# A change to a kernel

A Trainium2 kernel in raw Bass. Each change is traced through the code before it is run; then its result is given, and at the end why.

## The inputs

From the reference program:

~~~python
D_MODEL = 1024
BATCH = 1
SEQ = 256
DEPTH = 1
MEM_LEN = 256
HEAD_DIM = 64
LRU_WIDTH = D_MODEL // 2
LRU_BLOCKS = 8
LRU_BLOCK_W = LRU_WIDTH // LRU_BLOCKS
CONV_W = 4
LRU_C = 8.0
MOBA_HEADS = 4
MOBA_WIDTH = MOBA_HEADS * HEAD_DIM
MOBA_BLOCK = 256
MOBA_TOPK = 3
Q_CHUNK = 128
MEM_HEADS = 4
MEM_WIDTH = MEM_HEADS * HEAD_DIM
MIX_WIDTH = LRU_WIDTH + MOBA_WIDTH + MEM_WIDTH
IN_WIDTH = 2 * LRU_WIDTH + 3 * MOBA_WIDTH + MEM_WIDTH
D_FF = ((8 * D_MODEL // 3 + 127) // 128) * 128
NORM_EPS = 1e-6
DEPTH_2 = 2
CONV_DIM = 512
CONV_WIDTH = 3
NSA_HEADS = 8
NSA_GROUPS = 2
HEADS_PER_GROUP = NSA_HEADS // NSA_GROUPS
ROT_DIM = HEAD_DIM // 4
ROPE_THETA = 500000.0
CMP_BLOCK = 32
CMP_STRIDE = 16
CMP_HIDDEN = 256
SLC_BLOCK = 64
N_SELECT = 16
WINDOW = 512
MEM_HEAD_DIM = 128
D_FF_2 = 2816
Q_BLOCK = 128
EPS = 1e-6
NEG = -1e30
BIG = 1e30
MIX_IN = 3 * CONV_DIM + NSA_HEADS * HEAD_DIM + 6 * NSA_GROUPS * HEAD_DIM + 3 * NSA_HEADS + MEM_HEADS * MEM_HEAD_DIM + 3 * D_MODEL
def setup_inputs(seed=0):
    out = dict(first_inputs(seed))
    for name, value in second_inputs(seed + 1).items():
        if name != "x":
            out[name + "_2"] = value
    return out
def setup_inputs(seed=0):
    import zlib
    import numpy as np
    out = dict(_drawn_inputs(seed))
    spreads = {}
    factors = {'ffn1_norm': 3.093,
     'mix_norm': 3.153,
     'mem_norm': 8.0,
     'lru_a_b': 55.08,
     'lru_x_b': 46.236,
     'moba_q_norm': 8.0,
     'moba_k_norm': 8.0,
     'mem_q_norm': 8.0,
     'mem_k_norm': 8.0,
     'ffn2_norm': 10.843,
     'mem_norm_2': 39.869,
     'cmp_pos_k_2': 64.0,
     'cmp_k_b1_2': 200.0,
     'cmp_v_b1_2': 200.0,
     'lru_conv_b': 4.967,
     'ffn1_norm_pre_2': 38.467,
     'ffn1_norm_post_2': 55.275,
     'mix_norm_post_2': 30.786,
     'cmp_pos_v_2': 8.0,
     'cmp_k_w1_2': 8.0,
     'cmp_k_w2_2': 8.0,
     'cmp_v_w1_2': 8.0,
     'cmp_v_w2_2': 8.0,
     'w_branch_nsa_2': 6.361,
     'ffn2_norm_pre_2': 44.349,
     'ffn2_norm_post_2': 64.0,
     'conv_w_2': 4.635,
     'w_branch_conv_2': 4.719}
    for name, (base, spread) in spreads.items():
        noise = np.random.default_rng([zlib.crc32(name.encode()), seed]).standard_normal(out[name].shape)
        drawn = base * np.exp(spread * noise) if base else spread * noise
        out[name] = __import__('jax').numpy.asarray(drawn.astype(out[name].dtype))
    for name, factor in factors.items():
        out[name] = (out[name] * factor).astype(out[name].dtype)
    return out
~~~

## The kernel

This version passes the check below. Parts that the changes do not touch are left out, as marked.

~~~python
from contextlib import ExitStack
import numpy as np
import concourse.bass as bass
from concourse import mybir
F32 = mybir.dt.float32
F32R = mybir.dt.float32r
I32 = mybir.dt.int32
ALU = mybir.AluOpType
ACT = mybir.ActivationFunctionType
AX_X = mybir.AxisListType.X
P = 128
T = 256
TT = T // P
D = 1024
KD = D // P
D_FF = 2816
LAYERS = 2
# ... lines 18 to 22 left out
HD = 64
# ... lines 24 to 30 left out
CMP_HIDDEN = 256
CMP_PAIRS = CMP_BLOCK // 2
GROUPS = 2
# ... lines 34 to 39 left out
UNIT = 2048
RING = 3
CHUNK = 256
CHUNKS = D_FF // CHUNK
FFN_UNITS = 3 * CHUNKS
# ... lines 45 to 48 left out
B1_UNITS = B1_FFN2 + FFN_UNITS
L_FFN1 = 0
L_MEM = L_FFN1 + FFN_UNITS
L_CONV = L_MEM + 4
L_KV, L_Q, L_KVS, L_QMEM, L_STEPS = L_CONV + 6, L_CONV + 7, L_CONV + 9, L_CONV + 11, L_CONV + 13
L_MERGE = [L_STEPS + k for k in (0, 3, 6, 7)] + [L_STEPS + k for k in range(8, 16)]
L_CMP = (L_STEPS + 1, L_STEPS + 4)
L_EXACT = [n + half for n in L_CMP for half in range(2)]
L_BR = L_STEPS + 16
L_OUT = L_BR + 6
# ... lines 59 to 64 stand in the diff
F_MERGE = [21, 24, 29, 32] + list(range(34, 42))
F_CMP, F_HID, F_ROT, F_KCVC, F_FILLS = (22, 27), (26, 31), (23, 25, 28, 30), 33, 42
assert F1_FILLS % 3 == 0 and F_FILLS % 3 == 0
S1_GATE, S1_SMALL = 0, 8
S1_HEADS = {"q": 4, "k": 5, "mem_k": 6, "mem_q": 7}
S_GATE, S_GATE_T, S_PLAIN, S_ROT, S_HID, S_KCVC, S_SMALL = 0, 1, 2, (4, 5, 7, 8), (6, 9), 10, 11
# ... lines 71 to 76 stand in the diff
CONV_STEP = 3
CONV_FREE = 8
def merge_parts(p):
# ... lines 80 to 82 left out
    first = 4 + 2 * t
# ... lines 84 to 87 left out
    at = 0
# ... lines 89 to 100 left out
class Section:
    def __init__(self, layer=None):
        self.layer = layer
    def at(self, first, per_layer, k):
        return k if self.layer is None else self.layer * per_layer + (first + k)
    def unit(self, n):
# ... lines 107 to 114 stand in the diff
        return self.at(F1_FILLS, F_FILLS, f)
def wait(eng, sem, value):
    if not isinstance(value, int) or value > 0:
        eng.wait_ge(sem, value)
class Steps:
    def __init__(self, eng, sem, first, per_layer):
        self.eng, self.sem, self.totals = eng, sem, (first, per_layer)
    def enter(self, sec):
        self.sec, self.n = sec, 0
# ... lines 124 to 134 left out
class Job:
    def __init__(self, q, k, v, bias, scale, keys, causal, m, row, tile, first, last, factor=None):
        self.q, self.k, self.v, self.bias, self.scale = q, k, v, bias, scale
        self.keys, self.causal, self.m, self.row = keys, causal, m, row
        self.tile, self.first, self.last, self.factor = tile, first, last, factor
# ... lines 140 to 150 left out
    def pt_width(self):
        return T * self.key_tiles - sum(self.span(kt) for kt in range(self.key_tiles))
def build(nc, stream, b1_params, l_params, post_in, x_in, xT_in, mem1_in, mem1T_in, mem2_in, mem2T_in, pos_in, const_in, alibi_in, out):
    with ExitStack() as ctx:
        plan = {"at": -(-nc.sbuf_base // 64) * 64}
        def room(size):
            start = plan["at"]
            plan["at"] += -(-size // 32) * 32
            assert plan["at"] <= nc.sbuf_usable_end, plan["at"]
            return start
        def place(name, shape, start, dtype=F32):
            return nc.alloc_sbuf_tensor_at(name, shape, dtype, offset=start).ap()
        def new(name, shape, dtype=F32):
            return place(name, shape, room(4 * int(np.prod(shape[1:]))), dtype)
        raw = new("raw", [P, RING, UNIT])
# ... lines 166 to 172 stand in the diff
        heads1 = place("heads1", [P, TT, 16, HD], r_scaled)
        rot = place("rot", [P, TT, 16, HD], r_scaled)
        params = new("params", [P, max(B1P_N, LP_N)])
        plan["at"] = X_AT
        xT_hi = new("xT_hi", [P, KD, T], F32R)
        xT_lo = new("xT_lo", [P, KD, T], F32R)
        post = new("post", [P, D])
        r_memk = room(4096)
        memkT = place("memkT", [P, 4, T], r_memk)
        lru_y = place("lru_y", [P, LRU_TILES, T], r_memk)
        memv = new("memv", [P, TT, 512])
        r_big = room(24576)
# ... lines 185 to 237 left out
        hid = [new(f"hid{c}", [P, 2, GROUPS * N_CMP]) for c in range(2)]
        kcT = new("kcT", [P, GROUPS * N_CMP])
        vc = new("vc", [P, GROUPS, HD])
        gates = new("gates", [P, TT, GATES])
        pos_i = new("pos_i", [P, TT], I32)
        angle = new("angle", [P, 6, TT * ROT])
        trig = new("trig", [P, 2, TT, ROT])
        sums = new("sums", [P, 32])
        var = new("var", [P, 32])
        rstd = new("rstd", [P, 32])
        ysums = new("ysums", [P, 2 * TT])
        neg_half = new("neg_half", [P, 32])
        minus_one = new("minus_one", [P, LRU_TILES])
        norm_eps = new("norm_eps", [P, TT])
        half_rstd = new("half_rstd", [P, TT])
        norm_row = new("norm_row", [P, T])
        row_scale = new("row_scale", [P, TT])
        mem_row = new("mem_row", [P, T])
        soft = new("soft", [P, 2, 3, TT])
        passed = new("passed", [P, LAYERS * len(L_EXACT)])
        lam_t = new("lam_t", [P, 7, LRU_TILES])
        def cst(name):
            at, n = CONST[name]
            return const[:, at:at + n]
        def b1p(name):
            at, n = B1P[name]
# ... lines 264 to 271 left out
            return ctx.enter_context(nc.psum_tensor(name, [P, 4, 512], F32))
        acc = psum("acc")
        work = psum("work")
# ... lines 275 to 280 stand in the diff
        sq_ready, pow_asked, pow_ready = sem("sq_ready"), sem("pow_asked"), sem("pow_ready")
        xs_ready, xT_ready = sem("xs_ready"), sem("xT_ready")
        xhi_ready, xlo_ready = sem("xhi_ready"), sem("xlo_ready")
# ... lines 284 to 298 left out
        values_done, tile_hi, tile_lo = sem("values_done"), sem("tile_hi"), sem("tile_lo")
# ... lines 300 to 388 left out
        def sums_ready(eng, sec, r, n, i, c):
            if i == 0:
                eng.wait_ge(sum0_ready, sec.at(3, 3, r + 1))
            elif c == 1:
                eng.wait_ge(unit_used, sec.unit(n + 1))
            elif r == 1:
                eng.wait_ge(unit_used, sec.unit(n))
            else:
                eng.wait_ge(sum1_ready, sec.at(2, 2, r // 2 + 1))
        def exact(sec, n):
            return sec.layer is not None and n in L_EXACT
# ... lines 400 to 413 left out
        def first_part(tile, h):
            return tile[:, UNIT // 2 * h:UNIT // 2 * (h + 1)]
        def turned_bank(r, k=0):
            return acc[:, r, :] if k == 2 else (work[:, 2, :], work[:, 3, :], acc[:, 0, :], acc[:, 1, :])[r]
        def x_gain(sec, k):
            return (b1p if sec.layer is None else lp)("g_x")[:, KD * (k - k // 2):KD * (k - k // 2) + KD]
# ... lines 420 to 424 left out
        def _(sp):
            def load(n, trip=0):
# ... lines 427 to 435 stand in the diff
                sp.dma_start(first_part(raw[:, 0, :], h), first_part(stream[0], h)).then_inc((first_landed, landed[0])[h], 16)
            load(1)
            for i in range(TT):
                sp.dma_start(x[:, i, :], x_in[P * i:P * i + P, :]).then_inc(x_loaded[i], 16)
            load(2)
            sp.dma_start(params[:, KD * 3:B1P_N], b1_params[:, KD * 3:B1P_N]).then_inc(params_loaded, 16)
# ... lines 442 to 454 stand in the diff
                    sp.wait_ge(x_ready, 12 * (1 + LAYERS) - 3 + 2 * i + c)
                    sp.dma_start(out[P * i:P * i + P, cols(c)], x[:, i, cols(c)]).then_inc(stored, 16)
            sp.wait_ge(stored, 64)
        @block.gpsimd
        def _(pool):
# ... lines 460 to 496 left out
            for layer in range(LAYERS):
                for k, place in enumerate([both] + mem_norm + [post_norm[0], x_norm[0], post_norm[1], x_norm[1]] + post_norm + [both] + post_norm):
                    root(Section(layer), k, place)
        @block.scalar
# ... lines 501 to 510 stand in the diff
                    act.wait_ge(unit_used, sec.unit(n - RING + 1))
                    act.wait_ge(landed[s], sec.landed(n))
                nc.scalar.activation(hi[:, s, begin:end], raw[:, s, begin:end], ACT.Copy).then_inc(hi_ready if end == UNIT else hi_piece, 1)
            def load_post(sec, r):
                act.dma_start(post, post_in[bass.ds(sec.layer * 3 + r, 1)].to_broadcast([P, D])).then_inc(post_loaded, 16)
            def x_squares(sec, r, i):
                for c in range(2):
                    if sec.layer is None and r == -1:
# ... lines 519 to 547 left out
            def first_split_high(h):
                act.wait_ge((first_landed, landed[0])[h], 16)
# ... lines 550 to 553 left out
                if h == 1:
                    ins.then_inc(hi_ready, 1)
            def mem_row_out(sec):
                act.wait_ge(spread_turned, mem_row_at(sec))
                nc.scalar.activation(mem_row, work[:, 3, 0:T], ACT.Copy, scale=ROOT_D).then_inc(row_ready, 1)
            def row_out(sec, k):
                act.wait_ge(spread_turned, row_at(sec, k))
                nc.scalar.activation(norm_row, work[:, 2, 0:T], ACT.Copy, scale=ROOT_D).then_inc(row_ready, 1)
# ... lines 562 to 566 left out
            def ffn(sec, u0, k, begin=None, mem_gain=None, more=True, middle=None):
# ... lines 568 to 571 left out
                def high_h(j, n, trip=0):
                    act.wait_ge(h_ready, c0 + j + 1)
                    if n is not None:
                        act.wait_ge(unit_used, sec.unit(n + 1) + trip * RING)
                    nc.scalar.activation(hT_hi.rearrange("p f t -> p (f t)"), h_sb, ACT.Copy).then_inc(hThi_ready, 1)
                def tile_silu_out(i):
# ... lines 578 to 580 left out
                    else:
                        act.wait_ge(unit_used, sec.unit(u0 + 2))
# ... lines 583 to 591 left out
                else:
# ... lines 593 to 598 left out
                    nc.scalar.activation(hT_hi.rearrange("p f t -> p (f t)"), work[:, 3, :], ACT.Copy).then_inc(hThi_ready, 1)
# ... lines 600 to 627 left out
                nc.scalar.activation(hT_last[0].rearrange("p f t -> p (f t)"), h_sb, ACT.Copy).then_inc(hThi_ready, 1)
# ... lines 629 to 638 left out
            def by_unit(sec, f, n, trip=0):
                act.wait_ge(unit_used, sec.unit(n + 1) + trip * RING)
# ... lines 641 to 649 left out
            def copy_out(bank, dst, func=ACT.Copy):
                nc.scalar.activation(dst, bank, func).then_inc(evac_done, 1)
# ... lines 652 to 659 left out
            def copy_pT(sec, n, job):
                act.wait_ge(pT_ready, sec.at(*JOBS, n + 1))
                if probs(sec, n) is probT:
                    wait(act, values_done, sec.at(*PAIRS, n // 2))
                r, w = job.rows(0), job.pt_width()
                nc.scalar.activation(probs(sec, n)[0:r, n % 2, 0:w], score_bank(n)[0:r, 0:w], ACT.Copy).then_inc(pT_copied, 1)
            def high_tile(sec, n, job):
                if job.tile_done:
                    act.wait_ge(values_done, sec.at(*PAIRS, n // 2 + 1))
                    nc.scalar.activation(tile_dst(sec, job.tile)[0], tile_bank(sec, job.tile), ACT.Copy).then_inc(tile_hi, 1)
# ... lines 670 to 706 left out
            for w in range(2):
                bank = by_unit(sec, F1_LRU_X + w, B1_LRU_X + w)
                nc.scalar.activation(lru_in[:, 2 * w:2 * w + 2, CONV_W - 1:], bank.rearrange("p (c t) -> p c t", c=2),
                                     ACT.Copy).then_inc(evac_done, 1)
# ... lines 711 to 715 left out
            for w in range(4):
                bank = by_small(sec, F1_GATE + w, S1_GATE + w)
                dst, bias = (lru_r, b1p("a_b")) if w < 2 else (lru_i, b1p("x_b"))
# ... lines 719 to 722 left out
            def head_out(name):
                kind = HEADS[name]
# ... lines 725 to 740 left out
            for i in range(TT):
                bank = by_rows(sec, F1_VC, B1_VC + 1, i, 2)
                nc.scalar.activation(v_sb[:, i, :, :].rearrange("p s n -> p (s n)"), bank[:, 0:T], ACT.Copy)
                nc.scalar.activation(heads1[:, i, 8:12, :].rearrange("p h d -> p (h d)"), bank[:, T:2 * T],
                                     ACT.Copy).then_inc(evac_done, 1)
# ... lines 746 to 768 left out
            for c in range(0, LRU_TILES, 2):
                act.wait_ge(lruy_ready, c // 2 + 1)
                nc.scalar.activation(mix_hi[:, c:c + 2, :], lru_y[:, c:c + 2, :], ACT.Copy).then_inc(lruhi_ready, 1)
# ... lines 772 to 785 left out
            for layer in range(LAYERS):
# ... lines 787 to 813 left out
                for c in range(2):
                    for g in range(GROUPS):
                        part = bank[HD * g:HD * g + HD, T * c:T * c + T]
# ... lines 817 to 831 left out
                for i in range(TT):
                    bank = by_rows(sec, F_KVS, L_KVS + 1, i, 2).rearrange("p (s kv g d) -> p s kv g d", s=2, kv=2, g=GROUPS)
                    dst = rot[:, i, 8:16, :].rearrange("p (s g u) d -> p s g u d", s=2, g=GROUPS)
                    for u in range(2):
                        nc.scalar.activation(dst[:, :, :, u, :], bank[:, :, 0, :, :], ACT.Copy)
                    nc.scalar.activation(v_sb[:, i, :, :].rearrange("p s (g d) -> p s g d", g=GROUPS),
                                         bank[:, :, 1, :, :], ACT.Copy).then_inc(evac_done, 1)
# ... lines 839 to 847 left out
                def step_work(kind, k):
                    if kind == "merge":
                        split_high(sec, L_MERGE[k] + 2)
                        if k < 2:
                            split_high(sec, L_CMP[k] + 2)
                        merge_out(k)
                    elif kind == "cmp":
                        split_high(sec, L_CMP[k] + 3)
                        copy_out(by_unit(sec, F_CMP[k], L_CMP[k] + 1)[:, 0:CMP_HIDDEN], cmp_rows[k])
                    elif kind == "hid":
                        bank = by_small(sec, F_HID[k], S_HID[k])
                        for t in range(2):
                            ins = nc.scalar.activation(hid[k][:, t, :], bank[:, GROUPS * N_CMP * t:GROUPS * N_CMP * (t + 1)],
                                                       ACT.Gelu_apprx_tanh, bias=lp(("k_b1", "v_b1")[k])[:, t:t + 1])
                        ins.then_inc(evac_done, 1)
                    elif kind == "rot":
                        copy_out(by_small(sec, F_ROT[k], S_ROT[k]), pair(headT, k))
                    else:
                        bank = by_small(sec, F_KCVC, S_KCVC)
                        nc.scalar.activation(kcT, bank[:, 0:GROUPS * N_CMP], ACT.Copy)
                        copy_out(bank[0:N_CMP, T:T + GROUPS * HD], vc[0:N_CMP, :, :].rearrange("p g d -> p (g d)"))
                def sigmoid(b):
                    g = merge[:, KD * T * b:KD * T * (b + 1)]
                    nc.scalar.activation(g, g, ACT.Sigmoid).then_inc(gate_ready, 1)
# ... lines 872 to 880 stand in the diff
                        if end == 2 * KD:
                            if w == CONV_FREE:
                                act.wait_ge(convlo_ready, layer + 1)
                            merge_out(w)
                    if p == CONV_STEP:
                        nc.scalar.activation(br_hi[0], conv_y, ACT.Copy).then_inc(convhi_ready, 1)
# ... lines 887 to 902 left out
                for c in range(4):
                    act.wait_ge(merged_ready, layer * 4 + c + 1)
                    nc.scalar.activation(pair(merged_hi, c), pair(merged, c), ACT.Copy).then_inc(mhi_ready, 1)
# ... lines 906 to 916 left out
                ffn(sec, L_FFN2, 1, more=layer + 1 < LAYERS)
                post_sums(sec, 2, L_UNITS - 1, 0)
                if layer + 1 < LAYERS:
                    act.wait_ge(params_loaded, 16 * (3 + layer))
                    tile_x_high(Section(layer + 1), 0, 0)
                post_sums(sec, 2, L_UNITS - 1, 1)
                if layer + 1 < LAYERS:
                    split_high(sec, L_UNITS + 1)
        @block.vector
        def _(dve):
# ... lines 927 to 942 stand in the diff
                if end == UNIT:
                    ins.then_inc(lo_ready, 1)
# ... lines 945 to 973 left out
            def first_split_low(h):
                dve.wait_ge((first_hi, hi_ready)[h], 2 - h)
                nc.vector.tensor_tensor(first_part(lo[:, 0, :], h), first_part(raw[:, 0, :], h), first_part(hi[:, 0, :], h).bitcast(F32),
                                        ALU.subtract).then_inc((first_lo, lo_ready)[h], 1)
# ... lines 978 to 1010 left out
            def ffn(sec, u0, k, begin=None, mem_gain=None, more=True, middle=None):
                c0 = sec.at(2 * CHUNKS, 2 * CHUNKS, k * CHUNKS)
                def scaled_a(j, n, trip=0):
                    dve.wait_ge(unit_used, sec.unit(n + 1) + trip * RING)
                    wait(dve, h_ready, c0 + j)
                    nc.vector.tensor_tensor(silu_a.rearrange("p (c t) -> p c t", c=2), work[:, 0, :].rearrange("p (c t) -> p c t", c=2),
                                            norm_row.unsqueeze(1).to_broadcast([P, 2, T]), ALU.mult).then_inc(first_read, 1)
                def gated(j, n, trip=0):
                    dve.wait_ge(silu_ready, c0 + j + 1)
                    dve.wait_ge(unit_used, sec.unit(n + 1) + trip * RING)
                    wait(dve, hTlo_ready, c0 + j)
                    nc.vector.tensor_tensor(h_sb, silu_a, work[:, 1, :], ALU.mult).then_inc(h_ready, 1)
                def low_h(j, high, low):
                    dve.wait_ge(hThi_ready, c0 + j + 1)
                    nc.vector.tensor_tensor(low.rearrange("p f t -> p (f t)"), h_sb,
                                            high.rearrange("p f t -> p (f t)").bitcast(F32), ALU.subtract).then_inc(hTlo_ready, 1)
# ... lines 1027 to 1038 left out
                else:
# ... lines 1040 to 1045 left out
                    nc.vector.tensor_tensor(hT_lo.rearrange("p f t -> p (f t)"), work[:, 3, :],
                                            hT_hi.rearrange("p f t -> p (f t)").bitcast(F32), ALU.subtract).then_inc(hTlo_ready, 1)
# ... lines 1048 to 1123 left out
            def low_tile(sec, job):
                if job.tile_done:
                    dve.wait_ge(tile_hi, sec.at(*TILES, job.tile + 1))
                    high, low = tile_dst(sec, job.tile)
                    nc.vector.tensor_tensor(low, tile_bank(sec, job.tile), high.bitcast(F32), ALU.subtract).then_inc(tile_lo, 1)
# ... lines 1129 to 1154 left out
            def head_roots(first, n, scratch=squares):
                for i in range(TT):
                    part, square = heads1[:, i, first:first + n, :], scratch[:, i, 0:n, :]
# ... lines 1158 to 1164 left out
            def head_scaled(p, first, n):
                root_ready(sec, p)
                for i in range(TT):
                    part = heads1[:, i, first:first + n, :]
# ... lines 1169 to 1172 left out
            for half in range(2):
                split_low(sec, B1_LRU_X + half + 3)
                dve.wait_ge(evac_done, F1_LRU_X + half + 1)
# ... lines 1176 to 1251 left out
            for c in range(0, LRU_TILES, 2):
                dve.wait_ge(lruhi_ready, c // 2 + 1)
                nc.vector.tensor_tensor(mix_lo[:, c:c + 2, :], lru_y[:, c:c + 2, :], mix_hi[:, c:c + 2, :].bitcast(F32),
                                        ALU.subtract).then_inc(lrulo_ready, 1)
# ... lines 1256 to 1284 left out
            for layer in range(LAYERS):
# ... lines 1286 to 1321 left out
                for c, name in enumerate(("pos_k", "pos_v")):
                    nc.vector.memset(cmp_x[c][:, :, GROUPS * N_CMP:COLS], 0.0)
                    for g in range(GROUPS):
                        base = cmp_src[c][:, g, :]
# ... lines 1326 to 1349 left out
                def step_work(kind, k):
                    if kind == "merge":
                        split_low(sec, L_MERGE[k] + 2)
                    elif kind == "cmp":
                        split_low(sec, L_CMP[k] + 3)
                def merge_low(p):
                    for w, begin, end in merge_parts(p):
                        low_piece(sec, L_MERGE[w] + 2, P * begin, P * end, w - 4 + 1)
                jobs = jobs_of(sec)
                step_work("merge", 0)
                for p in range(len(jobs) // 2):
                    if p < 2:
# ... lines 1362 to 1373 stand in the diff
                        dve.wait_ge(convhi_ready, layer + 1)
                        nc.vector.tensor_tensor(br_lo[0], conv_y, br_hi[0].bitcast(F32), ALU.subtract).then_inc(convlo_ready, 1)
# ... lines 1376 to 1379 left out
                def merged_low(c):
                    dve.wait_ge(mhi_ready, layer * 4 + c + 1)
                    c2 = slice(2 * c, 2 * c + 2)
                    nc.vector.tensor_tensor(merged_lo[:, c2, :], merged[:, c2, :], merged_hi[:, c2, :].bitcast(F32),
                                            ALU.subtract).then_inc(mlo_ready, 1)
                for w in range(6):
                    split_low(sec, L_BR + w + 2)
                    b, half = w // 2, w % 2
# ... lines 1388 to 1394 left out
                    for k in range(2):
                        if k == 0:
                            dve.wait_ge(br_half, layer * 6 + w + 1)
                        else:
                            dve.wait_ge(unit_used, sec.unit(L_BR + w + 1))
# ... lines 1400 to 1432 left out
        def _(pe):
# ... lines 1434 to 1437 left out
            def parts_ready(sec, n, trip=0):
                pe.wait_ge(lo_ready, sec.unit(n + 1) + trip * RING)
            def rows_half(sec, n, half, i, dst, a_hi, a_lo, first=0, ready=None):
                s = sec.slot(n)
                for q in range(4):
# ... lines 1443 to 1445 left out
                    last = product(dst, a_hi[:, kt, P * i:P * i + P], a_lo[:, kt, P * i:P * i + P],
                                   hi[:, s, 512 * q:512 * q + 512], lo[:, s, 512 * q:512 * q + 512],
                                   half == first and q == 0, half != first and q == 3)
                return last
            def bank_free(sec, f, trip=0):
                wait(pe, evac_done, sec.fill(f - 2) + trip * 3)
            def rows_unit(sec, n, f, half, a=(xT_hi, xT_lo)):
                parts_ready(sec, n + half)
                for i in range(TT):
                    if half == 0:
                        bank_free(sec, f + i)
                    last = rows_half(sec, n + half, half, i, work[:, (f + i) % 3, :], *a)
                    if half == 1 and i == 0:
                        last.then_inc(row_first, 1)
                last.then_inc(unit_used, 1)
            def rows(sec, n, f, a=(xT_hi, xT_lo)):
# ... lines 1462 to 1468 stand in the diff
                    last = product(bank[:, T * c:T * c + T], hi[:, s, w], lo[:, s, w], a[0][:, kt, :], a[1][:, kt, :],
                                   kt == 0, kt == KD - 1)
                return last
# ... lines 1472 to 1476 left out
            def first_chunk(sec, n):
                def part_products(part, turn, kts):
                    s = sec.slot(n + part)
                    w, a = ((hi, xT_hi), (hi, xT_lo), (lo, xT_hi))[turn]
# ... lines 1481 to 1493 left out
                for h in range(2):
                    pe.wait_ge(xhi_ready, 2 * h + 2)
                    for c in range(2):
                        if h == 0:
                            pe.wait_ge(first_hi, c + 1)
                        elif c == 0:
                            pe.wait_ge(hi_ready, 1)
# ... lines 1501 to 1503 left out
                        first_products(h, 1, c)
                    pe.wait_ge((first_lo, lo_ready)[h], 1)
# ... lines 1506 to 1512 stand in the diff
                parts_ready(sec, n + 1)
                part_products(1, 2, range(KD)).then_inc(unit_used, 1)
            def token_chunk(sec, n, k):
                e = entry(sec, k)
                def tile_products(i, half, turn, ready=None):
                    s = sec.slot(n + half)
                    a, w = ((xT_hi, hi), (xT_lo, hi), (xT_hi, lo))[turn]
                    for q in range(4):
                        if ready is not None and q % 2 == 0:
                            pe.wait_ge(ready, tile_step(sec, k, i, 2 * half + q // 2))
# ... lines 1523 to 1535 stand in the diff
                parts_ready(sec, n + 1)
                tile_products(0, 1, 2).then_inc(tile_in, 1)
                for half in range(2):
                    tile_products(1, half, 0, tile_high)
                    tile_products(1, half, 1, tile_low)
                    tile_products(1, half, 2).then_inc(unit_used, 1)
# ... lines 1542 to 1550 left out
            def channels(sec, n, f, trip=0, a=(xT_hi, xT_lo), begin=0, end=2 * KD):
# ... lines 1552 to 1555 left out
                if end == 2 * KD:
                    last.then_inc(unit_used, 1)
# ... lines 1558 to 1589 left out
            def ffn(sec, u0, k, mem=False, following=None):
                c0 = sec.at(2 * CHUNKS, 2 * CHUNKS, k * CHUNKS)
                def chunk_in(n, j, trip):
                    for part in range(2):
                        pe.wait_ge((first_read, h_ready)[part], c0 + j)
                        parts_ready(sec, n + part, trip)
                        channel_steps(sec, work[:, part, :], n + part, (xT_hi, xT_lo)).then_inc(unit_used, 1)
                def out_tile(n, i, h, first=False, final=False, between=None):
                    s = sec.slot(n)
                    for c in range(2):
                        for f in range(2):
# ... lines 1601 to 1603 left out
                            last = product(acc[:, 2 * i + c, :], h[0][:, f, P * i:P * i + P], h[1][:, f, P * i:P * i + P],
                                           hi[:, s, w], lo[:, s, w], first and f == 0, final and f == 1)
# ... lines 1606 to 1608 left out
                def chunk_out(n, j, trip, first=False):
                    pe.wait_ge(hTlo_ready, c0 + j + 1)
                    parts_ready(sec, n, trip)
                    for i in range(TT):
                        last = out_tile(n, i, (hT_hi, hT_lo), first)
                    last.then_inc(unit_used, 1)
                def second_chunk_in(n, between=None):
                    for part in range(2):
                        if between and part == 1:
# ... lines 1618 to 1624 stand in the diff
                            w, a = ((hi, xT_hi), (hi, xT_lo), (lo, xT_hi))[turn]
                            for c in range(2):
                                for kt in range(KD):
                                    at = P * (KD * c + kt)
                                    last = nc.tensor.matmul(work[:, part, T * c:T * c + T], w[:, s, at:at + P], a[:, kt, :],
                                                            start=(turn, c, kt) == (0, 0, 0), stop=(turn, c, kt) == (2, 1, KD - 1))
                        last.then_inc(unit_used, 1)
                if sec.layer is None and k == 0:
# ... lines 1633 to 1656 left out
                out_tile(before, 1, (hT_hi, hT_lo)).then_inc(unit_used, 1)
                out_tile(last_unit, 1, hT_last, final=True, between=following).then_inc(unit_used, 1)
            def output(sec, n, a, ready, following, first=0):
# ... lines 1660 to 1662 left out
                for c in range(2):
# ... lines 1664 to 1666 left out
                    last.then_inc(unit_used, 1)
                parts_ready(sec, n + 2)
                for i in range(TT):
                    for c in range(2):
# ... lines 1671 to 1676 left out
                        elif i == 1:
                            last.then_inc(unit_used, 1)
# ... lines 1679 to 1703 left out
            def values(sec, p, jobs):
# ... lines 1705 to 1707 left out
                if jobs[a].first and jobs[a].tile >= banks:
                    pe.wait_ge(tile_lo, sec.at(*TILES, jobs[a].tile + 1 - banks))
# ... lines 1710 to 1737 left out
            def head_turn(name):
                kind = HEADS[name]
# ... lines 1740 to 1752 left out
            vc_half(1).then_inc(unit_used, 1)
# ... lines 1754 to 1756 left out
            for p in range(len(jobs) // 2):
                g, q = divmod(p, 2)
                channels(sec, B1_LRU_G + g, F1_LRU_G[g], begin=8 * q, end=8 * q + 8)
# ... lines 1760 to 1767 left out
                    if p + 1 == 2:
                        pe.wait_ge(evac_done, F1_MEMQ + 1)
                    scores(sec, p + 1, jobs)
# ... lines 1771 to 1776 stand in the diff
                elif kt < LRU_TILES and kt % 2 == 0:
                    pe.wait_ge(lrulo_ready, kt // 2 + 1)
            output(sec, B1_OUT, (mix_hi, mix_lo), mixed_ready, lambda: tile_turns(sec, 3, 0, range(4)), first=1)
            ffn(sec, B1_FFN2, 1, following=lambda: tile_turns(Section(0), 0, 0, range(4)))
            for layer in range(LAYERS):
# ... lines 1782 to 1788 left out
                with pe.Fori(0, 2) as trip:
# ... lines 1790 to 1816 left out
                channels(sec, L_QMEM + 1, F_QMEM[1])
                def compressed(c):
                    pe.wait_ge(cmpx_ready, layer * 2 + c + 1)
# ... lines 1820 to 1830 stand in the diff
                    n = GROUPS * N_CMP
                    for t in range(2):
                        last = nc.tensor.matmul(work[:, F_HID[c] % 3, n * t:n * t + n], cmp_rows[c][:, P * t:P * t + P], cst("stack")[:, 0:n],
# ... lines 1834 to 1848 left out
                def step_work(kind, k):
                    if kind == "merge":
                        channels(sec, L_MERGE[k], F_MERGE[k])
                    elif kind == "cmp":
                        compressed(k)
                    elif kind == "hid":
                        hidden(k)
                    elif kind == "rot":
                        pe.wait_ge(rot_ready, layer + 1)
                        if k % 2:
                            bank_free(sec, F_HID[k // 2])
                        transposes(sec, F_ROT[k], lambda c, i: rot[:, i, 4 * k + 2 * c:4 * k + 2 * c + 2, :].rearrange("p h d -> p (h d)"))
                    else:
                        compressed_out()
# ... lines 1863 to 1880 left out
                def branch(w):
# ... lines 1882 to 1894 left out
                    last.then_inc(unit_used, 1)
# ... lines 1896 to 1902 left out
                pe.wait_ge(tile_lo, sec.at(*TILES, TILES[1]))
# ... lines 1904 to 1917 left out
def turn_parts():
    rest, parts = TURN, []
    for bits in (5, 14, 23):
        part = np.floor(rest * 2.0 ** bits) / 2.0 ** bits
# ... lines 1922 to 1948 left out
def output_units(w, first=0):
# ... lines 1950 to 1960 left out
        at, n = table[name]
# ... lines 1962 to 1968 left out
        at = 64 * (n % 2)
# ... lines 1970 to 1975 left out
        at, n = CONST[name]
# ... lines 1977 to 2050 left out
~~~

## The check

Each version is built for the chip and then run in the instruction-level simulator with its race detector on. The run must end, and the outputs must be finite and agree with the reference within bounds. A version can fail by a data race, a semaphore race, a deadlock, NaN or inf, wrong values, a read of memory that it has not written, or a refusal by the build. The simulator fills memory that was never written with NaN and refuses most reads of bytes that still belong to an earlier tile.

## Change 1, to the kernel above

~~~diff
--- before.py
+++ after.py
@@ -59,6 +59,10 @@
 L_FFN2 = L_OUT + 4
 L_UNITS = L_FFN2 + FFN_UNITS
 UNITS = B1_UNITS + LAYERS * L_UNITS
+L_MOVED = L_STEPS + 3
+L_FREED_BY = {L_MOVED: L_STEPS - 2, L_STEPS + 6: L_STEPS, L_STEPS + 7: L_MOVED}
+EXACT = [B1_UNITS + layer * L_UNITS + n for layer in range(LAYERS) for n in L_EXACT]
+DIRECT = [B1_UNITS + layer * L_UNITS + L_CMP[1] + half for layer in range(LAYERS) for half in range(2)]
 F1_MEM, F1_LRU_X, F1_QK, F1_GATE, F1_VC, F1_MEMQ, F1_FILLS = 0, 2, 4, 6, 10, 12, 15
 F1_LRU_G = (13, 14)
 F_MEMK, F_MEMV, F_CONV, F_KV, F_GATE, F_Q, F_GATE_T, F_KVS, F_QMEM, F_PLAIN = 0, 2, 4, 10, 11, 12, 14, 15, (17, 20), 18
@@ -71,6 +75,7 @@
 STEP_WORK = {0: (("cmp", 0), ("rot", 0), ("merge", 1), ("rot", 1), ("hid", 0)),
              1: (("cmp", 1), ("rot", 2), ("merge", 2), ("rot", 3), ("hid", 1), ("merge", 3)),
              2: (("kcvc", 0),)}
+EVACUATED_AHEAD = 2
 HEADS = {"q": 0, "k": 1, "mem_q": 2, "mem_k": 3}
 EARLY_HEADS = ("q", "k", "mem_k")
 FIRST_NSA = 2
@@ -107,8 +112,15 @@
         return self.at(B1_UNITS, L_UNITS, n)
     def slot(self, n):
         return self.unit(n) % RING
+    def splits(self, n):
+        return self.unit(n) - sum(u < self.unit(n) for u in EXACT)
+    def home(self, n):
+        return self.slot(n - 2) if self.layer is not None and n == L_MOVED else self.slot(n)
+    def freed_by(self, n):
+        return L_FREED_BY.get(n, n - RING) if self.layer is not None else n - RING
     def landed(self, n):
-        return 16 * (self.unit(n) // RING + 1)
+        direct = sum(u <= self.unit(n) and u % RING == self.slot(n) for u in DIRECT)
+        return 16 * (self.unit(n) // RING + 1 - direct)
     def small(self, f):
         return self.at(S1_SMALL, S_SMALL, f)
     def fill(self, f):
@@ -166,7 +178,9 @@
         r_hi = room(4 * RING * UNIT)
         hi = place("hi", [P, RING, UNIT], r_hi, F32R)
         whole = place("whole", [P, RING, UNIT], r_hi)
-        lo = new("lo", [P, RING, UNIT], F32R)
+        r_lo = room(4 * RING * UNIT)
+        lo = place("lo", [P, RING, UNIT], r_lo, F32R)
+        whole_lo = place("whole_lo", [P, RING, UNIT], r_lo)
         x = new("x", [P, TT, D])
         r_scaled = room(8192)
         xs = place("xs", [P, TT, D], r_scaled)
@@ -275,6 +289,7 @@
         def sem(name):
             return ctx.enter_context(nc.semaphore(name))
         landed = [sem(f"landed{s}") for s in range(RING)]
+        direct_landed = [sem(f"direct_landed{half}") for half in range(2)]
         hi_ready, lo_ready, unit_used = sem("hi_ready"), sem("lo_ready"), sem("unit_used")
         ident_loaded, x_loaded, mem_loaded = sem("ident_loaded"), [sem(f"x_loaded{i}") for i in range(TT)], sem("mem_loaded")
         tables_loaded, half_set = sem("tables_loaded"), sem("half_set")
@@ -427,9 +442,18 @@
                 wait(sp, lo_ready, n - RING + 1 + trip * RING)
                 sp.dma_start(raw[:, n % RING, :], stream[n + trip * RING]).then_inc(landed[n % RING], 16)
             def load_turns(first, end):
-                with sp.Fori(0, (end - first) // RING) as trip:
+                turns = (end - first) // RING
+                with sp.Fori(0, turns) as trip:
                     for n in range(first, first + RING):
                         load(n, trip)
+                return first + RING * turns
+            def load_used(n, used):
+                sp.wait_ge(unit_used, used + 1)
+                sp.dma_start(raw[:, n % RING, :], stream[n]).then_inc(landed[n % RING], 16)
+            def load_direct(base, half):
+                n = base + L_CMP[1] + half
+                sp.wait_ge(unit_used, base + L_STEPS - 1 + 1)
+                sp.dma_start((whole, whole_lo)[half][:, (base + L_STEPS + 2) % RING, :], stream[n]).then_inc(direct_landed[half], 16)
             for h in range(2):
                 kts = slice(4 * h, 4 * h + 4)
                 sp.dma_start(xT_raw[:, kts, :].rearrange("p k t -> p (k t)"), xT_in[:, 4 * T * h:4 * T * h + 4 * T]).then_inc(xT_loaded[h], 16)
@@ -442,13 +466,20 @@
             at = RING
             for layer in range(LAYERS):
                 base = B1_UNITS + layer * L_UNITS
-                turns = (base + 1 - at) // RING
-                load_turns(at, at + RING * turns)
-                at += RING * turns
+                at = load_turns(at, base + 1)
                 sp.dma_start(params[:, 0:LP_N], l_params[layer]).then_inc(params_loaded, 16)
-            turns = (UNITS - at) // RING
-            load_turns(at, at + RING * turns)
-            for n in range(at + RING * turns, UNITS):
+                first = base + L_CMP[1]
+                at = load_turns(at, first)
+                for n in range(at, first):
+                    load(n)
+                load_direct(base, 0)
+                load_direct(base, 1)
+                load(first + 2)
+                load_used(first + 3, base + L_CMP[0])
+                load_used(first + 4, base + L_CMP[0] + 1)
+                at = first + 5
+            at = load_turns(at, UNITS)
+            for n in range(at, UNITS):
                 load(n)
             for i in range(TT):
                 for c in range(2):
@@ -501,10 +532,11 @@
         def _(act):
             def split_high(sec, n, trip=0):
                 s = sec.slot(n)
-                wait(act, unit_used, sec.unit(n - RING + 1) + trip * RING)
+                if exact(sec, n):
+                    return
+                wait(act, unit_used, sec.unit(sec.freed_by(n) + 1) + trip * RING)
                 act.wait_ge(landed[s], sec.landed(n) + trip * 16)
-                dst = (whole if exact(sec, n) else hi)[:, s, :]
-                nc.scalar.activation(dst, raw[:, s, :], ACT.Copy).then_inc(hi_ready, 1)
+                nc.scalar.activation(hi[:, sec.home(n), :], raw[:, s, :], ACT.Copy).then_inc(hi_ready, 1)
             def high_piece(sec, n, begin, end):
                 s = sec.slot(n)
                 if begin == 0:
@@ -872,9 +904,12 @@
                 jobs = jobs_of(sec)
                 step_work("merge", 0)
                 for p in range(len(jobs) // 2):
+                    ahead = EVACUATED_AHEAD if p == 1 else 0
+                    for kind, k in STEP_WORK.get(p, ())[:ahead]:
+                        step_work(kind, k)
                     for n in pair_of(p):
                         exps(sec, n, jobs[n])
-                    for kind, k in STEP_WORK.get(p, ()):
+                    for kind, k in STEP_WORK.get(p, ())[ahead:]:
                         step_work(kind, k)
                     for w, begin, end in merge_parts(p):
                         high_piece(sec, L_MERGE[w] + 2, P * begin, P * end)
@@ -927,16 +962,17 @@
             step = Steps(dve, dve_step, DVE_STEPS[0], DVE_STEPS[1])
             def split_low(sec, n, trip=0):
                 s = sec.slot(n)
-                dve.wait_ge(hi_ready, sec.unit(n + 1) + trip * RING)
                 if exact(sec, n):
                     k = len(L_EXACT) * sec.layer + L_EXACT.index(n)
                     nc.vector.memset(passed[:, k:k + 1], 0.0).then_inc(lo_ready, 1)
                     return
-                nc.vector.tensor_tensor(lo[:, s, :], raw[:, s, :], hi[:, s, :].bitcast(F32), ALU.subtract).then_inc(lo_ready, 1)
+                dve.wait_ge(hi_ready, sec.splits(n + 1) + trip * RING)
+                to = sec.home(n)
+                nc.vector.tensor_tensor(lo[:, to, :], raw[:, s, :], hi[:, to, :].bitcast(F32), ALU.subtract).then_inc(lo_ready, 1)
             def low_piece(sec, n, begin, end, count):
                 s = sec.slot(n)
                 if end == UNIT:
-                    dve.wait_ge(hi_ready, sec.unit(n + 1))
+                    dve.wait_ge(hi_ready, sec.splits(n + 1))
                 else:
                     dve.wait_ge(hi_piece, sec.at(*PIECES, count))
                 ins = nc.vector.tensor_tensor(lo[:, s, begin:end], raw[:, s, begin:end], hi[:, s, begin:end].bitcast(F32), ALU.subtract)
@@ -1362,12 +1398,15 @@
                         split_low(sec, L_CMP[p] + 2)
                     for n in pair_of(p):
                         score(sec, n, jobs[n])
+                    ahead = EVACUATED_AHEAD if p == 1 else 0
+                    for kind, k in STEP_WORK.get(p, ())[:ahead]:
+                        step_work(kind, k)
                     for n in pair_of(p):
                         normalise(sec, n, jobs[n])
                     if p > 1:
                         for n in pair_of(p - 2):
                             low_tile(sec, jobs[n])
-                    for kind, k in STEP_WORK.get(p, ()):
+                    for kind, k in STEP_WORK.get(p, ())[ahead:]:
                         step_work(kind, k)
                     merge_low(p)
                     if p == CONV_STEP + 1:
@@ -1462,7 +1501,7 @@
                 for half in range(2):
                     rows_unit(sec, n, f, half, a)
             def channel_steps(sec, bank, n, a, begin=0, end=2 * KD):
-                s = sec.slot(n)
+                s = sec.home(n)
                 for at in range(begin, end):
                     c, kt = divmod(at, KD)
                     w = slice(P * at, P * at + P)
@@ -1506,7 +1545,7 @@
                     for c in range(2):
                         last = first_products(h, 2, c)
                 last.then_inc(unit_used, 1)
-                pe.wait_ge(hi_ready, sec.unit(n + 2))
+                pe.wait_ge(hi_ready, sec.splits(n + 2))
                 part_products(1, 0, range(KD))
                 part_products(1, 1, range(KD))
                 norm_turned(sec, 0)
@@ -1523,13 +1562,13 @@
                         last = nc.tensor.matmul(work[:, i, :], a[:, 4 * half + q, P * i:P * i + P], w[:, s, 512 * q:512 * q + 512],
                                                 start=(half, turn, q) == (0, 0, 0), stop=(half, turn, q) == (1, 2, 3))
                     return last
-                pe.wait_ge(hi_ready, sec.unit(n + 1))
+                pe.wait_ge(hi_ready, sec.splits(n + 1))
                 tile_products(0, 0, 0, tile_high)
                 tile_products(0, 0, 1, tile_low)
                 parts_ready(sec, n)
                 tile_products(0, 0, 2)
                 tile_turns(sec, 3 * k, 1, (0, 1))
-                pe.wait_ge(hi_ready, sec.unit(n + 2))
+                pe.wait_ge(hi_ready, sec.splits(n + 2))
                 tile_products(0, 1, 0, tile_high)
                 tile_turns(sec, 3 * k, 1, (2, 3))
                 tile_products(0, 1, 1)
@@ -1618,7 +1657,7 @@
                             between()
                         pe.wait_ge((first_read, h_ready)[part], c0 + 1)
                         s = sec.slot(n + part)
-                        pe.wait_ge(hi_ready, sec.unit(n + part + 1))
+                        pe.wait_ge(hi_ready, sec.splits(n + part + 1))
                         for turn in range(3):
                             if turn == 2:
                                 parts_ready(sec, n + part)
@@ -1771,6 +1810,8 @@
             values(sec, p, jobs)
             def mixed_ready(kt):
                 if kt == LRU_TILES:
+                    pe.wait_ge(tile_lo, jobs[-1].tile - 1)
+                elif kt == KD - 2:
                     pe.wait_ge(tile_lo, jobs[-1].tile)
                 elif kt == KD - 1:
                     pe.wait_ge(tile_lo, jobs[-1].tile + 1)
@@ -1820,11 +1861,16 @@
                     bank_free(sec, F_CMP[c])
                     for half in range(2):
                         n, pairs = L_CMP[c] + half, CMP_PAIRS // 2
-                        parts_ready(sec, n)
+                        if c == 0:
+                            pe.wait_ge(landed[sec.slot(n)], sec.landed(n))
+                            unit = raw[:, sec.slot(n), :]
+                        else:
+                            pe.wait_ge(direct_landed[half], 16 * (layer + 1))
+                            unit = (whole, whole_lo)[half][:, sec.slot(L_STEPS + 2), :]
                         for q in range(pairs):
                             m, g = pairs * half + q, q % STACK
                             last = nc.tensor.matmul(work[COLS * g:COLS * g + COLS, F_CMP[c] % 3, 0:CMP_HIDDEN], cmp_x[c][:, m, :],
-                                                    whole[:, sec.slot(n), CMP_HIDDEN * q:CMP_HIDDEN * (q + 1)],
+                                                    unit[:, CMP_HIDDEN * q:CMP_HIDDEN * (q + 1)],
                                                     start=m < STACK, stop=m >= CMP_PAIRS - STACK)
                         last.then_inc(unit_used, 1)
                 def hidden(c):
~~~

### Trace

1. Hunks in order.
- Constants: L_MOVED, L_FREED_BY, EXACT and DIRECT, then EVACUATED_AHEAD = 2.
- Section: `splits` counts hi splits, `home` gives a hi/lo slot, `freed_by` names the unit that frees it, `landed` leaves out direct loads.
- Memory: `lo` is placed at r_lo, with an F32 alias `whole_lo`. Two semaphores `direct_landed` are added.
- SP: load_turns returns its end; load_used and load_direct are new; the layer loop is reordered.
- ACT: exact units are no longer copied, and two step works of p == 1 move before exps.
- DVE: the exact memset no longer waits, waits use `splits`, `home` is used, and the same two step works move before normalise.
- PE: channel_steps uses `home`, hi_ready waits use `splits`, mixed_ready is relaxed, and compressed reads raw, whole or whole_lo.

2. Numbers. FFN_UNITS = 33, so L_MEM = 33, L_CONV = 37, L_KV = 43, L_QMEM = 48, L_STEPS = 50. L_MERGE = 50, 53, 56, 57, 58..65; L_CMP = 51, 54; L_EXACT = 51, 52, 54, 55; L_BR = 66, L_OUT = 72, L_FFN2 = 76, L_UNITS = 109. L_FREED_BY = {53: 48, 56: 50, 57: 53}. Slots relative to the base: 48→0, 49→1, 50→2, 51→0, 52→1, 53→2, 54→0, 55→1, 56→2, 57→0, 58→1.

3. Is a hi/lo slot overwritten while in use? Unit 53 has home slot(51) = 0, last used by 48; ACT waits unit_used >= base+49. Unit 56 takes slot 2, last used by 50, wait base+51. Unit 57 takes slot 0 after 53, wait base+54. Unit 58 takes slot 1 after 55, wait base+56. Unit 59 follows 56 and unit 60 (pieces) follows 57. The low halves follow through hi_ready. Every occupant that `split_high` writes is covered by `sec.unit(sec.freed_by(n) + 1)`.

4. Direct loads. Unit 54 goes to hi slot 1 and 55 to lo slot 1, since `(base + L_STEPS + 2) % RING` is 52's slot. The previous owner of both is 49, and `sp.wait_ge(unit_used, base + L_STEPS - 1 + 1)` waits for base+50, so 49 is used. Unit 52 no longer touches hi or lo. PE waits `direct_landed[half]` at 16*(layer+1), one DMA of 16 per layer and half, with the next layer's DMA gated on later units. No two DMAs of one such semaphore are in flight.

5. Raw ring. Units 51 and 52 stay in raw slots 0 and 1 until PE reads them. Is either overwritten? The next raw load of slot 0 is 57, `load_used(first + 3, base + L_CMP[0])`, at unit_used >= base+52. Slot 1 gets 58 at base+53. Unit 53 in slot 2 waits lo_ready base+51, the low of 50. Unit 56 waits base+54, the low of 53; 59 waits base+57, the low of 56. Early memset increments could only mislead a wait whose last counted unit is exact, and none of these loads has one.

6. lo_ready order on DVE: merge 0 gives 52, p=0 gives 53, cmp 0 gives 54, merge 1 gives 55, p=1 gives 56, cmp 1 gives 57, merges 2 and 3 give 58 and 59. The order is by unit, so parts_ready(53) at base+54 means 53 is written. The move keeps the order because cmp 1 was already first.

7. hi_ready counts. For layer 0 unit 53, splits(54) = base+54-2, and ACT has incremented base+52 times after 53. For 56, base+57-4 likewise. In layer 1 four more are subtracted at all n. Loop trips add RING only in ranges without exact units. B1 values are unchanged.

8. landed: unit 57 is in the slot of 54, with one direct load in that slot for this layer, so one 16 is subtracted; 58 likewise for 55. For 51, PE expects its own load; the next increment of that semaphore waits for 51 to be used, so no other DMA can meet the wait.

9. SP loops. Layer 0 loads to base+53 by turns and then a remainder. Afterwards at = base+59, and to base+110 is 51 units, 17 turns, so layer 1's params DMA follows unit 0 of layer 1. The old loop ended on a multiple of 3 no later than base+1. The params write is therefore no earlier against its readers than before, and its loads need only low splits inside ffn2. The last stretch is 50 units: 16 turns and two single loads.

10. Is there a cycle? SP stops at unit 49's use with 51, 52 and 53 already issued. Unit 56 needs the low of 53, which needs ACT after 48. 57 needs 51, which PE reads from landed raw. ACT's early split of 57 needs 53 used and 57 landed. None of these waits points back.

11. Ahead work on ACT: cmp 1 copies cmp_rows[1] after unit 55, then rot 2 waits its small fill, and only then exps of pair 1. This would hang if PE turned pair 1's probabilities before STEP_WORK[1]. The PE pair loop is left out. The printed ACT order, with step work ahead of the merge pieces, fits PE doing steps while the softmax runs, and fills 27 and 28 need only evacuations up to 26. The aliases of cmp_rows and headT are also in omitted lines; ACT still waits for PE's products before writing.

12. Operands: raw, whole and whole_lo are F32, as the old whole was, and cmp_x keeps its type. Every column of the 2048 is landed by the DMA. `lo` keeps its size, so SBUF does not grow.

13. mixed_ready. If the last tile is 3, kt 4 now waits tile_lo >= 2 (tiles 0 and 1), kt 6 waits 3, and kt 7 waits 4. With two heads per 128 channels, tiles 0..3 match kt 4..7, so operands are covered. But does output's first bank hold tile 2? `rows_half` starts on half == first, and first=1 may make kt 4 the first write. tile_bank and output's destination are left out. If tile 2's bank were the first destination, the write could pass low_tile's read. The Trainium skill's PSUM page makes two engines on one bank and quadrant an error even at disjoint columns, so this stays the open risk. No printed line shows that sharing.

14. Weighing. The ring rework closes on every count. The riskiest new access is the direct DMA into hi and lo slot 1, closed by the unit_used wait for base+50. Behind it stand the relaxed tile_lo wait (a possible race) and the order of PE against the early evacuations (a possible hang), both resting on omitted lines. The forecast is that the version passes.

Verdict before the run: it passes the check (chance of passing: 70 in 100).

### Result

The version passed the check.

## Why change 1 passed

A near version failed with a semaphore race:

~~~text
SemaphoreRace: Activation (I-1266) increments semaphore 105:hi_ready from 137 to 138 and is not ordered after DVE (I-3263)'s wait for it >= 137, which can be met by DVE (I-3258) (incremented it to 135), DVE (I-3260) (incremented it to 136) and also by DVE (I-3258) (incremented it to 135) and this update: on hardware the wait may pass after either.
~~~

From that version to this one (the hunks that bear on the fault; 5 others are left out):

~~~diff
--- before.py
+++ after.py
@@ -62,4 +62,5 @@
 L_MOVED = L_STEPS + 3
 L_FREED_BY = {L_MOVED: L_STEPS - 2, L_STEPS + 6: L_STEPS, L_STEPS + 7: L_MOVED}
+EXACT = [B1_UNITS + layer * L_UNITS + n for layer in range(LAYERS) for n in L_EXACT]
 DIRECT = [B1_UNITS + layer * L_UNITS + L_CMP[1] + half for layer in range(LAYERS) for half in range(2)]
 F1_MEM, F1_LRU_X, F1_QK, F1_GATE, F1_VC, F1_MEMQ, F1_FILLS = 0, 2, 4, 6, 10, 12, 15
@@ -112,4 +113,6 @@
     def slot(self, n):
         return self.unit(n) % RING
+    def splits(self, n):
+        return self.unit(n) - sum(u < self.unit(n) for u in EXACT)
     def home(self, n):
         return self.slot(n - 2) if self.layer is not None and n == L_MOVED else self.slot(n)
@@ -961,9 +964,8 @@
                 s = sec.slot(n)
                 if exact(sec, n):
-                    k = 2 * (len(L_EXACT) * sec.layer + L_EXACT.index(n))
-                    nc.vector.memset(passed[:, k:k + 1], 0.0).then_inc(hi_ready, 1)
-                    nc.vector.memset(passed[:, k + 1:k + 2], 0.0).then_inc(lo_ready, 1)
+                    k = len(L_EXACT) * sec.layer + L_EXACT.index(n)
+                    nc.vector.memset(passed[:, k:k + 1], 0.0).then_inc(lo_ready, 1)
                     return
-                dve.wait_ge(hi_ready, sec.unit(n + 1) + trip * RING)
+                dve.wait_ge(hi_ready, sec.splits(n + 1) + trip * RING)
                 to = sec.home(n)
                 nc.vector.tensor_tensor(lo[:, to, :], raw[:, s, :], hi[:, to, :].bitcast(F32), ALU.subtract).then_inc(lo_ready, 1)
@@ -971,5 +973,5 @@
                 s = sec.slot(n)
                 if end == UNIT:
-                    dve.wait_ge(hi_ready, sec.unit(n + 1))
+                    dve.wait_ge(hi_ready, sec.splits(n + 1))
                 else:
                     dve.wait_ge(hi_piece, sec.at(*PIECES, count))
~~~

The easiest place to break is `hi_ready`, because exact units no longer pass through ACT. Every printed increment of it is now on ACT (`split_high`, `high_piece`, `first_split_high`), and waits count only real splits through `sec.splits(...)`. With a single in-order source, a value reached means that unit's high half is written.

The near version kept `sec.unit(n + 1)` and let DVE fill the gaps with `memset(...).then_inc(hi_ready, 1)`. The numbers fit 135 and 136 being DVE's increments for units 54 and 55, the wait for 137 being unit 56 (likely base 80, since the value of B1_UNITS is not printed), and ACT's 137 to 138 being unit 57. ACT splits 57 after `unit_used` and `landed` waits, neither of which follows DVE's wait for 56 or DVE's increment to 136. So the value can be made up of one DVE increment plus both ACT ones. The rule comes from the message: a wait must not be one that different sets of increments can meet.

`lo_ready` keeps the fillers safely: its printed increments are all on DVE. The direct loads hold through `sp.wait_ge(unit_used, base + L_STEPS - 1 + 1)` and their own semaphores.

The trace in hindsight. Steps 3 to 8 decided it: slots, load order and counts recount correctly, for example base+54-2 = base+52 for unit 53. Step 7 checks only the totals of `hi_ready`; it never says that ACT is the only engine that increments it, which is what the near version broke. Steps 11 and 13 rested on left-out lines (PE's pair loop, `tile_bank`, output's destination). The pass settles both doubts for the simulator: no hang and no reported conflict. A run on a chip is not run.

To carry over. When some units skip a stage whose semaphore is counted by unit number, check which engines increment that semaphore: lower the waited counts, or show that, for every wait, each increment it does not count is ordered after the wait or after the increments it counts.
